# A change to a kernel

A Trainium2 kernel in Tile. Each change is traced through the code before it is run; then its result is given, and at the end why.

## The inputs

From the reference program:

~~~python
D_MODEL = 1024
BATCH = 1
SEQ = 2048
DEPTH = 2
D_MIX = D_MODEL
DN_HEADS = 4
DN_DK = 128
DN_DV = 128
DN_CONV = 4
DN_CHUNK = 64
DN_WIDTH = DN_HEADS * DN_DV
DN_KEY_WIDTH = DN_HEADS * DN_DK
GLA_HEADS = 4
GLA_DK = 64
GLA_DV = 128
GLA_GATE_RANK = 16
GLA_TAU = 16.0
GLA_CHUNK = 16
GLA_WIDTH = GLA_HEADS * GLA_DV
GLA_KEY_WIDTH = GLA_HEADS * GLA_DK
IN_SIZES = (DN_KEY_WIDTH, DN_KEY_WIDTH, DN_WIDTH,
            DN_WIDTH,
            DN_HEADS, DN_HEADS,
            GLA_KEY_WIDTH, GLA_KEY_WIDTH, GLA_WIDTH,
            GLA_WIDTH,
            GLA_GATE_RANK)
D_IN_PROJ = 3 * 512 + 512 + 4 + 4 + 256 + 256 + 512 + 512 + 16
DEEPNORM_ALPHA = (2.0 * DEPTH) ** 0.25
DEEPNORM_BETA = (8.0 * DEPTH) ** -0.25
NORM_EPS = 1e-6
kernel_name = "hymba_style_gdn_gla_deepnorm"
_drawn_inputs = setup_inputs
def setup_inputs(seed: int = 0) -> dict:
    key = jax.random.key(seed)
    ks = jax.random.split(key, 12)
    f32 = jnp.float32
    x = jax.random.normal(ks[0], (BATCH, SEQ, D_MODEL), f32)
    col_scale = jnp.concatenate([
        jnp.ones((2 * DN_KEY_WIDTH,), f32),
        jnp.full((DN_WIDTH,), DEEPNORM_BETA, f32),
        jnp.ones((DN_WIDTH + 2 * DN_HEADS + 2 * GLA_KEY_WIDTH,), f32),
        jnp.full((GLA_WIDTH,), DEEPNORM_BETA, f32),
        jnp.ones((GLA_WIDTH + GLA_GATE_RANK,), f32)])
    w_in = jax.random.normal(ks[1], (DEPTH, D_MODEL, D_IN_PROJ), f32) * (D_MODEL ** -0.5) * col_scale
    conv_w = jax.random.normal(ks[2], (DEPTH, DN_CONV, DN_KEY_WIDTH * 2 + DN_WIDTH), f32) * (DN_CONV ** -0.5)
    dn_a_log = jnp.log(jax.random.uniform(ks[3], (DEPTH, DN_HEADS), f32, 1.0, 16.0))
    dt = jnp.exp(jax.random.uniform(ks[4], (DEPTH, DN_HEADS), f32, math.log(1e-3), math.log(1e-1)))
    dn_dt_bias = dt + jnp.log(-jnp.expm1(-dt))
    gla_gate_w2 = jax.random.normal(ks[5], (DEPTH, GLA_GATE_RANK, GLA_KEY_WIDTH), f32) * (GLA_GATE_RANK ** -0.5)
    gla_gate_b = 0.1 * jax.random.normal(ks[6], (DEPTH, GLA_KEY_WIDTH), f32)
    dn_norm_g = 1.0 + 0.02 * jax.random.normal(ks[7], (DEPTH, DN_DV), f32)
    gla_norm_g = 1.0 + 0.02 * jax.random.normal(ks[8], (DEPTH, GLA_DV), f32)
    w_out = jax.random.normal(ks[9], (DEPTH, D_MIX, D_MODEL), f32) * (D_MIX ** -0.5) * DEEPNORM_BETA
    ln_g = 1.0 + 0.02 * jax.random.normal(ks[10], (DEPTH, D_MODEL), f32)
    ln_b = 0.02 * jax.random.normal(ks[11], (DEPTH, D_MODEL), f32)
    return {"x": x, "w_in": w_in, "conv_w": conv_w, "dn_a_log": dn_a_log,
            "dn_dt_bias": dn_dt_bias, "gla_gate_w2": gla_gate_w2, "gla_gate_b": gla_gate_b,
            "dn_norm_g": dn_norm_g, "gla_norm_g": gla_norm_g, "w_out": w_out,
            "ln_g": ln_g, "ln_b": ln_b}
def setup_inputs(seed=0):
    import zlib
    import numpy as np
    out = dict(_drawn_inputs(seed))
    spreads = {}
    factors = {'gla_gate_b': 5.837, 'dn_norm_g': 8.0, 'gla_norm_g': 8.0}
    for name, (base, spread) in spreads.items():
        noise = np.random.default_rng([zlib.crc32(name.encode()), seed]).standard_normal(out[name].shape)
        drawn = base * np.exp(spread * noise) if base else spread * noise
        out[name] = __import__('jax').numpy.asarray(drawn.astype(out[name].dtype))
    for name, factor in factors.items():
        out[name] = (out[name] * factor).astype(out[name].dtype)
    return out
~~~

## The kernel

This version passes the check below. Parts that the changes do not touch are left out, as marked.

~~~python
import math
from contextlib import ExitStack
from functools import partial
import concourse.bass as bass
import concourse.tile as tile
from concourse import mybir
from concourse._compat import with_exitstack
F32 = mybir.dt.float32
F32R = mybir.dt.float32r
U8 = mybir.dt.uint8
AF = mybir.ActivationFunctionType
ALU = mybir.AluOpType
AX = mybir.AxisListType
PSUM = bass.MemoryType.PSUM
DRAM = bass.MemoryType.DRAM
P = 128
D = 1024
KT = D // P
BLK = 512
NC = BLK // P
HALF = 1024
NB = HALF // BLK
NCH = HALF // P
EPS = 1e-6
TAU = 16.0
Q0, K0, V0, Z0, B0, GQ0, GK0, GV0, GZ0, GR0 = 0, 512, 1024, 1536, 2048, 2056, 2312, 2568, 3080, 3592
SLOTS = {"xt": 4, "wh": 3, "wl": 3, "wr": 2, "oT": 10, "kT": 3, "kd": 3, "dec": 2, "U": 2, "Nn": 2, "lf": 2, "g4": 4,
         "qT": 2, "vb": 2, "raw": 2, "y": 3, "o": 2, "cc": 4, "ncc": 2, "sk": 2, "rk": 4, "sqq": 2, "ssd": 2, "rsd": 2,
         "ssq": 2, "rs": 2, "edec": 2, "bst": 2, "bmv": 2, "rst": 2, "nb": 2, "U32": 2}
BANKS = {"pj": 2, "tr": 3, "ch": 2, "mg": 1}
LEVELS_BLOCK = (64, 32, 16)
LEVELS_MASK = (8, 4, 2, 1)
@with_exitstack
def hymba_trunk(ctx: ExitStack, tc, x, w_in, conv_w, dn_a_log, dn_dt_bias, gla_gate_w2, gla_gate_b,
# ... lines 35 to 40 left out
    cp = ctx.enter_context(tc.tile_pool(name="cp", bufs=1))
    sb = ctx.enter_context(tc.tile_pool(name="sb", bufs=2))
    ps = ctx.enter_context(tc.tile_pool(name="ps", bufs=2, space=PSUM))
    dr = ctx.enter_context(tc.tile_pool(name="dr", bufs=2, space=DRAM))
    uid = [0]
    def T(shape, tag, dt=F32):
        uid[0] += 1
        return sb.tile(shape, dt, tag=tag, name=f"{tag}_{uid[0]}", bufs=SLOTS.get(tag, 1))
    def PS(shape, tag):
        uid[0] += 1
        return ps.tile(shape, F32, tag=tag, name=f"{tag}_{uid[0]}", bufs=BANKS[tag])
    def C(shape, name, dt=F32):
        return cp.tile(shape, dt, tag=name, name=name)
    def small(w, tag):
        return T([P, w], tag)
    ident = C([P, P], "ident")
    tri = C([P, P], "tri")
    strict = C([P, P], "strict")
    ones = C([P, P], "ones")
# ... lines 60 to 66 left out
    mhalf = C([P, 8], "mhalf")
# ... lines 68 to 74 left out
    lmask = {}
# ... lines 76 to 89 left out
        lmask[s] = m
# ... lines 91 to 105 left out
    qpad = [C([P, NC, 2, 64], f"qpad{i}") for i in range(2)]
    for t in qpad:
        nc.gpsimd.memset(t, 0.0)
    cw = C([P, 48], "cw")
    cwh = C([P, 48], "cwh")
    gd = C([P, 1], "gd")
# ... lines 112 to 120 left out
    def bc(ap, n):
        return ap.unsqueeze(2).to_broadcast([ap.shape[0], ap.shape[1], n])
    def load_w(src, n_k, width_parts, k0=0):
        raw = T([P, n_k, sum(w for _, w in width_parts)], "wr")
        o = 0
        for c0, w in width_parts:
            nc.sync.dma_start(raw[:, :, o:o + w],
                              src[k0 * P:(k0 + n_k) * P, c0:c0 + w].rearrange("(k p) c -> p k c", p=P))
            o += w
        hi = T([P, n_k, o], "wh", F32R)
        nc.scalar.copy(hi, raw)
        lo = T([P, n_k, o], "wl", F32R)
        nc.vector.tensor_tensor(out=lo, in0=raw, in1=hi.bitcast(F32), op=ALU.subtract)
        return hi, lo
    def load_group(l, c0):
        return load_w(w_in[l], KT, [(c0, P)])
    later, anchor, tables = [], [], []
    def issue_after(ins, prev):
        tc.add_manual_dep(ins.ins, prev.ins.name,
                          mybir.DependencyInfo(mybir.DependencyClass.NoSync, mybir.DependencyReason.DATA),
                          reason="order")
    def run_later():
        while later:
            later.pop(0)()
    def proj_group(w, xtb):
        hi, lo = w
        xh, xl = xtb
        acc = PS([P, BLK], "pj")
        for k in range(KT):
            nc.tensor.matmul(acc, hi[:, k, :], xh[:, k, :], start=(k == 0), stop=False)
            nc.tensor.matmul(acc, hi[:, k, :], xl[:, k, :], start=False, stop=False)
        for k in range(KT):
            nc.tensor.matmul(acc, lo[:, k, :], xh[:, k, :], start=False, stop=(k == KT - 1))
        return acc
    def load_row(src, t):
        row = T([P, D], "g4")
        nc.sync.dma_start(row, src[t:t + P, :])
        return row
    def prep_xt(rows):
        hi = T([P, KT, BLK], "xt", F32R)
        lo = T([P, KT, BLK], "xt", F32R)
# ... lines 162 to 172 left out
    def layer_params(l):
        nc.gpsimd.memset(halo, 0.0)
        cwr = T([48, P], "Tb")
        nc.sync.dma_start(cwr, conv_w[l].rearrange("k (g p) -> (k g) p", p=P))
        pt = PS([P, 48], "tr")
        nc.tensor.transpose(pt, cwr, ident[:48, :48])
        nc.vector.tensor_copy(cw, pt)
        nc.vector.tensor_scalar(out=cwh, in0=cw, scalar1=0.5, scalar2=None, op0=ALU.mult)
        nc.sync.dma_start(gd, dn_norm_g[l].rearrange("(p o) -> p o", o=1))
        nc.sync.dma_start(gg, gla_norm_g[l].rearrange("(p o) -> p o", o=1))
        raw = T([50, 256], "Y")
        w2, bias = gla_gate_w2[l], gla_gate_b[l].rearrange("(o e) -> o e", o=1)
        for r, w in ((0, w2), (16, bias), (17, w2), (33, bias), (34, w2)):
# ... lines 186 to 194 left out
        nc.vector.tensor_scalar(out=nega, in0=nega, scalar1=-1.0, scalar2=None, op0=ALU.mult)
    def load_v(l, p, with_small, between=lambda: None):
        parts = [(GV0 + 256 * p, 256)]
        if with_small:
            parts += [(GR0, 16), (B0, 8)]
        ws = []
        for k0, n in (((0, 3), (3, 3), (6, 2)) if with_small else ((0, 4), (4, 4))):
            h, lo = load_w(w_in[l], n, parts, k0)
            between()
            ws += [(h[:, i, :], lo[:, i, :]) for i in range(n)]
        return ws
    def proj_v(ws, xtb, b, sm):
        wd = ws[0][0].shape[-1]
        v = T([P, NC, 256], "g4")
# ... lines 209 to 221 left out
    def dn_gates(sm):
        W = NCH * 4
# ... lines 224 to 234 left out
        nc.scalar.activation(e, e, AF.Exp, scale=-1.0)
# ... lines 236 to 250 left out
        row = T([W, P], "Tb")
        nc.vector.tensor_copy(row, pr)
        grow = dr.tile([NCH, 4, P], F32, tag="gr", name=f"gr_{uid[0]}", bufs=2)
        nc.sync.dma_start(grow.rearrange("c h t -> (c h) t"), row)
        return (beta, eg), (ngc, grow)
    def dn_decay(cums, n, decd):
        ngc, grow = cums
        h, b = divmod(n, NB)
        d = T([P, NC, P], "dec")
        nc.sync.dma_start(d, grow[b * NC:(b + 1) * NC, h, :].unsqueeze(0).to_broadcast([P, NC, P]))
        nc.gpsimd.affine_select(out=d, in_=d, pattern=[[0, NC], [1, P]], base=0, channel_multiplier=-1,
                                compare_op=ALU.is_ge, fill=-1e30)
        for c in range(NC):
            i = (b * NC + c) * 4 + h
            r = nc.scalar.activation(d[:, c, :], d[:, c, :], AF.Exp, bias=ngc[:, i:i + 1])
            if n == 0 and c == 0:
                issue_after(r, anchor[-1])
        nc.sync.dma_start(decd[n].rearrange("p (c t) -> p c t", c=NC), d)
    def gla_split(sm):
        hi, lo, gr = sm[:, :, 0:16], sm[:, :, 17:33], sm[:, :, 34:50]
        nc.scalar.copy(hi.bitcast(F32R), gr)
        nc.vector.tensor_tensor(out=lo, in0=gr, in1=hi, op=ALU.subtract)
        nc.vector.tensor_copy(gr, hi)
    def gla_gates(sm, p, b):
        pt = PS([50, NC, P], "tr")
# ... lines 276 to 282 left out
        nc.scalar.activation(a, pz, AF.Abs)
        issue_after(nc.scalar.activation(a, a, AF.Exp, scale=-1.0), tables[-1])
        nc.scalar.activation(a, a, AF.Ln, bias=1.0)
        nc.vector.scalar_tensor_tensor(out=a, in0=pz, scalar=0.0, in1=a, op0=ALU.min, op1=ALU.subtract)
        B = T([P, BLK], "lf")
        for c in range(NC):
            cs = slice(c * P, (c + 1) * P)
            nc.vector.tensor_tensor_scan(out=B[:, cs], data0=ones, data1=a[:, cs], initial=0.0,
                                         op0=ALU.mult, op1=ALU.add)
        return B
    def finish_head(o, gain):
        pt = PS([P, NC, P], "ch")
        for c in range(NC):
            tc.keep_in_program_order(nc.tensor.transpose(pt[:, c, :], o[:, c, :], ident))
        oT = T([P, BLK], "oT")
        nc.scalar.activation(oT, pt.rearrange("p c t -> p (c t)"), AF.Copy, scale=gain)
        return oT
    def gla_qk(pq, pk):
        qT = T([P, BLK], "qT")
        kT = T([P, BLK], "kT")
        nc.scalar.activation(qT, pq, AF.Copy, scale=0.125)
        nc.scalar.copy(kT, pk)
        return qT, kT
    def gla_block(p, qk, B, v, S):
        it = 1.0 / TAU
        qT, kT = qk
        B3 = B.rearrange("p (c t) -> p c t", c=NC)
        QE = T([P, BLK], "vb")
        EB = T([P, BLK], "y")
        anchor.append(nc.scalar.activation(EB, B, AF.Exp, scale=it))
        nc.vector.tensor_tensor(out=QE, in0=qT, in1=EB, op=ALU.mult)
        edec = small(NC, "edec")
        nc.vector.tensor_copy(edec, EB.rearrange("p (c t) -> p c t", c=NC)[:, :, P - 1])
        A = T([P, NC, 2, P], "g4")
        nc.gpsimd.memset(A, 0.0)
        banks = [PS([P, BLK], "tr") for _ in range(2)]
        d32 = [t[:, 0:256].rearrange("p (k c i) -> p k c i", k=2, c=NC) for t in banks]
        d64 = [t[0:64, 256:512].rearrange("p (c i) -> p c i", c=NC) for t in banks]
        for c in range(NC):
            for h in range(2):
                for j in range(0, P, 32):
                    r, cs = slice(64 * h, 64 * h + 64), slice(c * P + j, c * P + j + 32)
                    nc.tensor.matmul(d32[h][j:j + 32, 0, c, :], kT[r, cs], qT[r, cs], start=True, stop=True)
        def level(s):
            n = BLK // (2 * s)
            w = T([P, 515], "raw")[:, 0:BLK]
            w3 = w.rearrange("p (n t) -> p n t", n=n)
            Bn = B.rearrange("p (n t) -> p n t", n=n)
            nc.vector.tensor_tensor(out=w3, in0=Bn, in1=Bn[:, :, s - 1:s].to_broadcast([P, n, 2 * s]),
                                    op=ALU.subtract)
            nc.scalar.activation(w3[:, :, 0:s], w3[:, :, 0:s], AF.Exp, scale=-it)
            nc.scalar.activation(w3[:, :, s:], w3[:, :, s:], AF.Exp, scale=it)
            lv = T([P, BLK], "y")
            l3 = lv.rearrange("p (n t) -> p n t", n=n)
            nc.vector.tensor_tensor(out=l3[:, :, 0:s], in0=w3[:, :, 0:s],
                                    in1=kT.rearrange("p (n t) -> p n t", n=n)[:, :, 0:s], op=ALU.mult)
            nc.vector.tensor_tensor(out=l3[:, :, s:], in0=w3[:, :, s:],
                                    in1=qT.rearrange("p (n t) -> p n t", n=n)[:, :, s:], op=ALU.mult)
            return lv
        for s in LEVELS_BLOCK:
            lv = level(s)
            for c in range(NC):
                for h in range(2):
                    r = slice(64 * h, 64 * h + 64)
                    for j in range(0, P, 2 * s):
                        dst = (d64[h][:, c, :] if s == 64 else d32[h][j:j + s, 1, c, :] if s == 32
                               else d32[h][j:j + s, 0, c, s:])
                        nc.tensor.matmul(dst, lv[r, c * P + j:c * P + j + s], lv[r, c * P + j + s:c * P + j + 2 * s],
                                         start=True, stop=True)
        run_later()
        Ad = T([P, NC, 2, 32], "Y")
        for h in range(2):
            nc.scalar.copy(A[0:64, :, h, 64:128], d64[h])
            for j in (0, 64):
                nc.scalar.copy(A[j:j + 32, :, h, j + 32:j + 64], d32[h][j:j + 32, 1])
            nc.vector.tensor_tensor(out=Ad[:, :, h, :], in0=d32[h][:, 0], in1=m0.unsqueeze(1).to_broadcast([P, NC, 32]),
                                    op=ALU.mult)
        for s in LEVELS_MASK:
            n = BLK // (2 * s)
            q3 = qT.rearrange("p (n t) -> p n t", n=n)[:, :, s:]
            Bn = B.rearrange("p (n t) -> p n t", n=n)
            w = T([P, 515], "raw")[:, 0:BLK]
            if s > 1:
                w3 = w.rearrange("p (n t) -> p n t", n=n)
                nc.vector.tensor_tensor(out=w3, in0=Bn, in1=Bn[:, :, s - 1:s].to_broadcast([P, n, 2 * s]),
                                        op=ALU.subtract)
                nc.scalar.activation(w3[:, :, 0:s], w3[:, :, 0:s], AF.Exp, scale=-it)
                nc.scalar.activation(w3[:, :, s:], w3[:, :, s:], AF.Exp, scale=it)
                e3 = w3[:, :, s:]
                nc.vector.tensor_tensor(out=w3[:, :, 0:s], in0=w3[:, :, 0:s],
                                        in1=kT.rearrange("p (n t) -> p n t", n=n)[:, :, 0:s], op=ALU.mult)
                left = w
            else:
                e3 = w[:, 0:n].unsqueeze(2)
                nc.vector.tensor_tensor(out=e3, in0=Bn[:, :, 1:2], in1=Bn[:, :, 0:1], op=ALU.subtract)
                nc.scalar.activation(e3, e3, AF.Exp, scale=it)
                left = kT
            qp = qpad[s in (8, 2)]
            for h in range(2):
                r = slice(64 * h, 64 * h + 64)
                dst = qp[r, :, h, :].rearrange("p c (n s) -> p c n s", s=s)
                c4 = lambda t: t[r].rearrange("p (c n) s -> p c n s", c=NC)
                nc.vector.tensor_tensor(out=dst, in0=c4(e3), in1=c4(q3), op=ALU.mult)
            pl = PS([P, NC, 2, 16], "tr")
            for c in range(NC):
                for j in range(0, P, 32):
                    nc.tensor.matmul(pl[j:j + 32, c, :, :], left[:, c * P + j:c * P + j + 32],
                                     qp[:, c, :, j // 2:j // 2 + 16], start=True, stop=True)
            dst = Ad.rearrange("p c h (n t) -> p (c h) n t", t=2 * s)[:, :, :, s:]
            msk = lmask[s].rearrange("p (n s) -> p n s", s=s).unsqueeze(1).to_broadcast([P, 2 * NC, 16 // s, s])
            nc.vector.copy_predicated(dst, msk, pl.rearrange("p c h (n s) -> p (c h) n s", s=s))
        for j in range(0, P, 32):
            copy = nc.vector.tensor_copy if j % 64 else nc.scalar.copy
            copy(A[j:j + 32, :, :, j:j + 32], Ad[j:j + 32])
        KE = T([P, 515], "raw")[:, 0:BLK]
        nc.vector.tensor_tensor(out=KE.rearrange("p (c t) -> p c t", c=NC),
                                in0=B3[:, :, P - 1:P].to_broadcast([P, NC, P]), in1=B3, op=ALU.subtract)
        nc.scalar.activation(KE, KE, AF.Exp, scale=it)
        nc.vector.tensor_tensor(out=KE, in0=KE, in1=kT, op=ALU.mult)
        pt = PS([P, NC, P], "tr")
        for c in range(NC):
            nc.tensor.transpose(pt[:, c, :], KE[:, c * P:(c + 1) * P], ident)
        kend = T([P, NC, P], "kd")
        nc.scalar.copy(kend, pt)
        os_ = [T([P, NC, P], "o") for _ in range(2)]
        ssq = small(2 * NC, "ssq")
        for c in range(NC):
            cs = slice(c * P, (c + 1) * P)
            pn = PS([P, P], "mg")
            for h in range(2):
                r = slice(64 * h, 64 * h + 64)
                po = PS([P, P], "ch")
                nc.tensor.matmul(po, A[:, c, h, :], v[:, c, h * P:(h + 1) * P], start=True, stop=False)
                nc.tensor.matmul(po, QE[r, cs], S[r, :], start=False, stop=True)
                nc.scalar.activation(T([P, P], "sq", mybir.dt.bfloat16), po, AF.Square, scale=P ** -0.5, accum_out=ssq[:, 2 * c + h:2 * c + h + 1])
                nc.vector.tensor_copy(os_[h][:, c, :], po)
                nc.tensor.matmul(pn[r, :], kend[:, c, r], v[:, c, h * P:(h + 1) * P], start=True, stop=True)
            nc.vector.scalar_tensor_tensor(out=S, in0=S, scalar=edec[:, c:c + 1], in1=pn, op0=ALU.mult, op1=ALU.add)
            s2 = ssq[:, 2 * c:2 * c + 2]
            nc.vector.tensor_scalar(out=s2, in0=s2, scalar1=EPS, scalar2=None, op0=ALU.add)
            nc.gpsimd.tensor_tensor(out=s2, in0=s2, in1=mhalf[:, 0:2], op=ALU.pow)
            for h in range(2):
                nc.scalar.activation(os_[h][:, c, :], os_[h][:, c, :], AF.Copy, scale=ssq[:, 2 * c + h:2 * c + h + 1])
        return [(os_[h], gg) for h in range(2)]
    def conv_silu(acc, grp, dst_tag, by_tanh=False):
        raw = T([P, 515], "raw")
        nc.gpsimd.tensor_copy(raw[:, 0:3], halo[:, grp, :])
        nc.scalar.copy(raw[:, 3:515], acc)
        nc.gpsimd.tensor_copy(halo[:, grp, :], raw[:, 512:515])
        w = cwh if by_tanh else cw
        y = T([P, BLK], "y")
        nc.scalar.activation(y, acc, AF.Copy, scale=w[:, 36 + grp:37 + grp])
        for k in (2, 1, 0):
            nc.vector.scalar_tensor_tensor(out=y, in0=raw[:, k:k + BLK], scalar=w[:, 12 * k + grp:12 * k + grp + 1],
                                           in1=y, op0=ALU.mult, op1=ALU.add)
        dst = T([P, BLK], dst_tag)
        if by_tanh:
            nc.scalar.activation(dst, y, AF.Tanh)
            nc.vector.scalar_tensor_tensor(out=dst, in0=dst, scalar=1.0, in1=y, op0=ALU.add, op1=ALU.mult)
        else:
            nc.scalar.activation(dst, y, AF.Silu)
        return dst
    def transpose4(src):
        pt = PS([P, NC, P], "tr")
        for c in range(NC):
            nc.tensor.transpose(pt[:, c, :], src[:, c * P:(c + 1) * P], ident)
        return pt
    def sumsq4(pt, dst):
        for c in range(NC):
            nc.scalar.activation(T([P, P], "sq", mybir.dt.bfloat16), pt[:, c, :], AF.Square, accum_out=dst[:, c:c + 1])
    def diag4(Nb):
        return bass.AP(Nb.tensor, Nb.offset, [Nb.ap[0], (4 * 32 + 4, 8), (32, 4), (1, 4)])
    def dn_cols(gates, h, b):
        beta, eg = gates
        hs = lambda t: t.rearrange("p (c h) -> p c h", h=4)[:, b * NC:(b + 1) * NC, h]
        return hs(beta), eg.rearrange("p f (c h) -> p f c h", h=4)[:, :, b * NC:(b + 1) * NC, h]
    def dn_keys(l, h, b, wk, xtb, gates, decd):
        beta, eg = dn_cols(gates, h, b)
        dec = T([P, NC, P], "dec")
        nc.sync.dma_start(dec, decd[h * NB + b].rearrange("p (c t) -> p c t", c=NC))
        kT = conv_silu(proj_group(wk, xtb), 4 + h, "kT", h == 0 and b == 0)
        pt = transpose4(kT)
        sk = small(NC, "sk")
        sumsq4(pt, sk)
        nc.vector.tensor_scalar(out=sk, in0=sk, scalar1=EPS, scalar2=None, op0=ALU.add)
        kd = T([P, NC, P], "kd")
        nc.vector.tensor_tensor(out=kd, in0=pt, in1=bc(eg[:, 1], P), op=ALU.mult)
# ... lines 470 to 480 left out
        Nn = T([P, NC, P], "Nn")
# ... lines 482 to 491 left out
        nd = dr.tile([NC, P, 32], F32, tag="nd", name=f"nd_{l}_{h}_{b}_{uid[0]}", bufs=3)
# ... lines 493 to 495 left out
        V = T([P, 8, 4, 4], "V")
        nc.vector.tensor_copy(V, diag4(Nb))
        nc.gpsimd.memset(V.rearrange("p n j i -> p n (j i)")[:, :, 0:16:5], 1.0)
        t8 = T([P, 8, 2], "t8")
        def axpy(dst, a, m, w):
            nc.vector.tensor_tensor(out=t8[:, :, 0:w], in0=a, in1=m, op=ALU.mult)
            nc.vector.tensor_tensor(out=dst, in0=dst, in1=t8[:, :, 0:w], op=ALU.add)
# ... lines 503 to 507 left out
        for n in range(8):
            w, t4 = 4 * n, tinit[:, :, 4 * n:4 * n + 4]
            if n:
# ... lines 511 to 513 left out
                R = T([P, 4, 4], "R")
                nc.vector.tensor_reduce(R, tmp, axis=AX.X, op=ALU.add)
                nc.vector.tensor_tensor(out=R, in0=R, in1=t4, op=ALU.add)
            else:
                R = t4
# ... lines 519 to 523 left out
        ud = dr.tile([NC, 4, 8, 4, 32], F32, tag="ud", name=f"ud_{l}_{h}_{b}_{uid[0]}", bufs=3)
# ... lines 525 to 528 left out
    def dn_merge(keys):
        kT, kd, dec, cc, rk, Nn, U32 = keys
        U = T([P, NC, P], "U")
# ... lines 532 to 540 left out
        py = PS([P, NC, 32], "mg")
# ... lines 542 to 545 left out
        Y = T([P, NC, 64], "Y")[:, :, 0:32]
# ... lines 547 to 557 left out
        py = PS([P, NC, 64], "mg")
# ... lines 559 to 567 left out
    def dn_rest(h, b, wv, wq, xtb, gates, keys, S):
        kT, kd, dec, cc, rk = keys[0:5]
        _, eg = dn_cols(gates, h, b)
        pt = transpose4(conv_silu(proj_group(wv, xtb), 8 + h, "y"))
        vb = T([P, NC, P], "vb")
        nc.vector.tensor_tensor(out=vb, in0=pt, in1=bc(rk, P), op=ALU.mult)
        qT = conv_silu(proj_group(wq, xtb), h, "qT")
# ... lines 575 to 578 left out
        at = T([P, NC, P], "at")
# ... lines 580 to 584 left out
        U = dn_merge(keys)
        o = T([P, NC, P], "o")
        ssq = small(NC, "ssd")
        def scale_o(c):
            tc.keep_in_program_order(
                nc.scalar.activation(o[:, c, :], o[:, c, :], AF.Copy, scale=ssq[:, c:c + 1]))
        for c in range(NC):
# ... lines 592 to 616 left out
            s1 = ssq[:, c:c + 1]
            nc.vector.tensor_tensor(out=s1, in0=s1, in1=sq_[:, c:c + 1], op=ALU.add)
            nc.gpsimd.tensor_tensor(out=s1, in0=s1, in1=mhalf[:, 0:1], op=ALU.pow)
        scale_o(NC - 1)
        return o, gd
    def gate(w, xtb, get, by_tanh=False):
        acc = proj_group(w, xtb)
        oT = get()
        y = T([P, BLK], "y")
        if by_tanh:
            nc.scalar.activation(y, acc, AF.Tanh, scale=0.5)
            nc.vector.scalar_tensor_tensor(out=y, in0=y, scalar=1.0, in1=acc, op0=ALU.add, op1=ALU.mult)
            nc.vector.scalar_tensor_tensor(out=oT, in0=oT, scalar=0.5, in1=y, op0=ALU.mult, op1=ALU.mult)
        else:
            nc.scalar.activation(y, acc, AF.Silu)
            nc.vector.tensor_tensor(out=oT, in0=oT, in1=y, op=ALU.mult)
    def load_wo(l, n):
        hi = T([P, KT, BLK], "xt", F32R)
        lo = T([P, KT, BLK], "xt", F32R)
        for k in range(0, KT, 2):
            ks = slice(k, k + 2)
            raw = T([P, 2, BLK], "g4")
            nc.sync.dma_start(raw, w_out[l][k * P:(k + 2) * P, n * BLK:(n + 1) * BLK]
                              .rearrange("(k p) c -> p k c", p=P))
            nc.scalar.copy(hi[:, ks, :], raw)
            nc.vector.tensor_tensor(out=lo[:, ks, :], in0=raw, in1=hi[:, ks, :].bitcast(F32), op=ALU.subtract)
        return hi, lo
    def split_o(c, oTs, og):
        b, cs = c // NC, slice((c % NC) * P, (c % NC + 1) * P)
        oh = T([P, KT, P], "wh", F32R)
        ol = T([P, KT, P], "wl", F32R)
        gl = T([P, 4, P], "o")
        nc.sync.dma_start(gl, og[b][:, :, cs].rearrange("h p t -> p h t"))
        parts = [(slice(e, e + 1), oTs[e][b][:, cs].unsqueeze(1)) for e in range(4)] + [(slice(4, 8), gl)]
        for ks, src in parts:
            nc.scalar.copy(oh[:, ks, :], src)
            nc.vector.tensor_tensor(out=ol[:, ks, :], in0=src, in1=oh[:, ks, :].bitcast(F32), op=ALU.subtract)
        return oh, ol
    def out_half(o2, wo, n, y, st):
        (oh, ol), (wh, wl) = o2, wo
        acc = PS([P, BLK], "pj")
        for k in range(KT):
            nc.tensor.matmul(acc, oh[:, k, :], wh[:, k, :], start=(k == 0), stop=False)
            nc.tensor.matmul(acc, oh[:, k, :], wl[:, k, :], start=False, stop=False)
        for k in range(KT):
            nc.tensor.matmul(acc, ol[:, k, :], wh[:, k, :], start=False, stop=(k == KT - 1))
        nc.vector.scalar_tensor_tensor(out=y, in0=y, scalar=alpha, in1=acc, op0=ALU.mult, op1=ALU.add)
        nc.vector.bn_stats(st[:, n, :], y)
    def norm_rows(ys, st, lng, lnb, dst):
        mv = T([P, 2], "bmv")
        nc.vector.bn_aggr(mv, st)
        rst = small(1, "rst")
        nc.vector.tensor_scalar(out=rst, in0=mv[:, 1:2], scalar1=EPS, scalar2=None, op0=ALU.add)
        nc.gpsimd.tensor_tensor(out=rst, in0=rst, in1=mhalf[:, 0:1], op=ALU.pow)
        for n, y in enumerate(ys):
            nc.vector.scalar_tensor_tensor(out=y, in0=y, scalar=mv[:, 0:1], in1=lng[n], op0=ALU.subtract, op1=ALU.mult)
        for n, y in enumerate(ys):
            cs = slice(n * BLK, (n + 1) * BLK)
            nc.vector.scalar_tensor_tensor(out=y, in0=y, scalar=rst, in1=lnb[n], op0=ALU.mult, op1=ALU.add)
            nc.sync.dma_start(dst[:, cs], y)
    def out_proj(l, so, do, src, dst, oTs, og, wo, last):
        lng, lnb = [], []
        for dst_, src_, tag in ((lng, ln_g[l], "dec"), (lnb, ln_b[l], "Nn")):
# ... lines 680 to 697 left out
    cur = x[0]
    for l in range(depth):
        if l == depth - 1:
            nxt = out[0]
        else:
            nxt = [dr.tile([HALF, D], F32, tag=f"xs{i}", name=f"xs_{l}_{i}", bufs=1) for i in range(n_half)]
# ... lines 704 to 712 left out
        for hf in range(n_half):
            t0 = hf * HALF
            src, so = (cur, t0) if not isinstance(cur, list) else (cur[hf], 0)
            dst, do = (nxt, t0) if not isinstance(nxt, list) else (nxt[hf], 0)
            sm = T([P, NCH, 58], "sm")
            nc.gpsimd.memset(sm, 1.0)
            og = [dr.tile([4, P, BLK], F32, tag=f"og{b}", name=f"og_{l}_{hf}_{b}", bufs=2) for b in range(NB)]
            oTs = [[None] * NB for _ in range(4)]
            keys, wk = {}, {}
            def keys_of(n):
                h, b = divmod(n, NB)
                if h < 4:
                    if b == 0:
                        wk[h] = load_group(l, K0 + P * h)
                    keys[n] = dn_keys(l, h, b, wk[h], xt[b], gates, decd)
            xt, vt, lfs, qk, wqk, og_t = [], {}, {}, {}, {}, {}
            def gla_load(p, b):
                lfs[p, b] = gla_gates(sm, p, b)
                if b == 0:
                    wqk[p] = load_group(l, GQ0 + P * p), load_group(l, GK0 + P * p)
                qk[p, b] = gla_qk(*(proj_group(w, xt[b]) for w in wqk[p]))
            def gla(p, b):
                outs = gla_block(p, qk[p, b], lfs[p, b], vt[p, b], Sg[p])
                og_t[p, b] = [None, None]
                def finish(h):
                    og_t[p, b][h] = finish_head(*outs[h])
                later.extend([lambda: finish(0), lambda: finish(1)])
# ... lines 740 to 749 left out
            decd = dr.tile([4 * NB, P, BLK], F32, tag="decd", name=f"decd_{l}_{hf}", bufs=2)
# ... lines 751 to 763 left out
            gla_load(1, 1)
            for n in range(4, 4 * NB):
                dn_decay(cums, n, decd)
            keys_of(0)
            def gla_gate(e):
                w = load_group(l, GZ0 + P * e)
                for b in range(NB):
                    get = lambda: og_t[e // 2, b][e % 2]
                    gate(w, xt[b], get, e == 0)
                    nc.sync.dma_start(og[b][e], get())
            def dn_gate(hs, bs=range(NB)):
                for b in bs:
                    for h in hs:
                        if (h, "z") not in wk:
                            wk[h, "z"] = load_group(l, Z0 + P * h)
                        gate(wk[h, "z"], xt[b], lambda: oTs[h][b])
            gla_gate(0)
            gla(1, 1)
            gates_at = {0: (gla_gate, 1), 1: (gla_gate, 2), 2: (gla_gate, 3), 3: (dn_gate, [0]), 5: (dn_gate, [1])}
            def dn_finish(h, b, t):
                oTs[h][b] = finish_head(*t)
            for h in range(4):
                for b in range(NB):
# ... lines 787 to 801 left out
        cur = nxt
_INS = ["x", "w_in", "conv_w", "dn_a_log", "dn_dt_bias", "gla_gate_w2", "gla_gate_b", "dn_norm_g", "gla_norm_g",
        "w_out", "ln_g", "ln_b"]
def kernel(**inputs):
# ... lines 806 to 812 left out
    for name in _INS:
        a = _np.ascontiguousarray(inputs[name])
        arrays[f"in_{name}_dram"] = a
        args.append(nc.dram_tensor(f"in_{name}_dram", a.shape, _mybir.dt.from_np(a.dtype), kind="ExternalInput").ap())
    args.append(nc.dram_tensor("out_0_dram", inputs["x"].shape, F32, kind="ExternalOutput").ap())
# ... lines 818 to 822 left out
~~~

## The check

Each version is built for the chip and then run in the instruction-level simulator with its race detector on. The run must end, and the outputs must be finite and agree with the reference within bounds. A version can fail by a data race, a semaphore race, a deadlock, NaN or inf, wrong values, a read of memory that it has not written, or a refusal by the build. The simulator fills memory that was never written with NaN and refuses most reads of bytes that still belong to an earlier tile. Tile gives a tile its slot at its first write; tiles of one tag take their slots in the order in which the code first writes them, while other ready work may be reordered; a deadlock over slots is found when the kernel is built.

## Change 1, to the kernel above

~~~diff
--- before.py
+++ after.py
@@ -24,7 +24,7 @@
 EPS = 1e-6
 TAU = 16.0
 Q0, K0, V0, Z0, B0, GQ0, GK0, GV0, GZ0, GR0 = 0, 512, 1024, 1536, 2048, 2056, 2312, 2568, 3080, 3592
-SLOTS = {"xt": 4, "wh": 3, "wl": 3, "wr": 2, "oT": 10, "kT": 3, "kd": 3, "dec": 2, "U": 2, "Nn": 2, "lf": 2, "g4": 4,
+SLOTS = {"xt": 4, "wh": 3, "wl": 3, "wr": 2, "oT": 6, "kT": 3, "kd": 3, "dec": 2, "U": 2, "Nn": 2, "lf": 2, "g4": 4, "tt": 1, "lv": 2, "Sc": 3,
          "qT": 2, "vb": 2, "raw": 2, "y": 3, "o": 2, "cc": 4, "ncc": 2, "sk": 2, "rk": 4, "sqq": 2, "ssd": 2, "rsd": 2,
          "ssq": 2, "rs": 2, "edec": 2, "bst": 2, "bmv": 2, "rst": 2, "nb": 2, "U32": 2}
 BANKS = {"pj": 2, "tr": 3, "ch": 2, "mg": 1}
@@ -103,11 +103,10 @@
     for r in range(4):
         nc.vector.tensor_copy(tinit[:, r, :].rearrange("p (g r) -> p g r", r=4)[:, :, r], oh8)
     halo = C([P, 12, 3], "halo")
-    qpad = [C([P, NC, 2, 64], f"qpad{i}") for i in range(2)]
+    qpad = [C([P, 2, BLK], f"qpad{i}") for i in range(1)]
     for t in qpad:
         nc.gpsimd.memset(t, 0.0)
     cw = C([P, 48], "cw")
-    cwh = C([P, 48], "cwh")
     gd = C([P, 1], "gd")
     gg = C([P, 1], "gg")
     w2b = C([50, 256], "w2b", F32R)
@@ -134,7 +133,7 @@
         return hi, lo
     def load_group(l, c0):
         return load_w(w_in[l], KT, [(c0, P)])
-    later, anchor, tables = [], [], []
+    later, anchor, tables, silus = [], [], [], []
     def issue_after(ins, prev):
         tc.add_manual_dep(ins.ins, prev.ins.name,
                           mybir.DependencyInfo(mybir.DependencyClass.NoSync, mybir.DependencyReason.DATA),
@@ -177,7 +176,6 @@
         pt = PS([P, 48], "tr")
         nc.tensor.transpose(pt, cwr, ident[:48, :48])
         nc.vector.tensor_copy(cw, pt)
-        nc.vector.tensor_scalar(out=cwh, in0=cw, scalar1=0.5, scalar2=None, op0=ALU.mult)
         nc.sync.dma_start(gd, dn_norm_g[l].rearrange("(p o) -> p o", o=1))
         nc.sync.dma_start(gg, gla_norm_g[l].rearrange("(p o) -> p o", o=1))
         raw = T([50, 256], "Y")
@@ -263,8 +261,8 @@
         for c in range(NC):
             i = (b * NC + c) * 4 + h
             r = nc.scalar.activation(d[:, c, :], d[:, c, :], AF.Exp, bias=ngc[:, i:i + 1])
-            if n == 0 and c == 0:
-                issue_after(r, anchor[-1])
+            issue_after(r, anchor[-1])
+            anchor[-1] = r
         nc.sync.dma_start(decd[n].rearrange("p (c t) -> p c t", c=NC), d)
     def gla_split(sm):
         hi, lo, gr = sm[:, :, 0:16], sm[:, :, 17:33], sm[:, :, 34:50]
@@ -284,12 +282,19 @@
         issue_after(nc.scalar.activation(a, a, AF.Exp, scale=-1.0), tables[-1])
         nc.scalar.activation(a, a, AF.Ln, bias=1.0)
         nc.vector.scalar_tensor_tensor(out=a, in0=pz, scalar=0.0, in1=a, op0=ALU.min, op1=ALU.subtract)
-        B = T([P, BLK], "lf")
-        for c in range(NC):
-            cs = slice(c * P, (c + 1) * P)
-            nc.vector.tensor_tensor_scan(out=B[:, cs], data0=ones, data1=a[:, cs], initial=0.0,
-                                         op0=ALU.mult, op1=ALU.add)
-        return B
+        f = T([P, BLK], "lf")
+        anchor.append(nc.scalar.activation(f, a, AF.Exp, scale=1.0 / TAU))
+        return f
+    def span_decays(f):
+        t = T([P, BLK], "tt")
+        spans, o, prev = {1: f}, 0, f
+        for s in (2, 4, 8, 16, 32, 64, 128):
+            n = BLK // s
+            cur = t[:, o:o + n]
+            p2 = prev.rearrange("p (n t) -> p n t", t=2)
+            nc.gpsimd.tensor_tensor(out=cur, in0=p2[:, :, 0], in1=p2[:, :, 1], op=ALU.mult)
+            spans[s], o, prev = cur, o + n, cur
+        return spans
     def finish_head(o, gain):
         pt = PS([P, NC, P], "ch")
         for c in range(NC):
@@ -303,144 +308,125 @@
         nc.scalar.activation(qT, pq, AF.Copy, scale=0.125)
         nc.scalar.copy(kT, pk)
         return qT, kT
-    def gla_block(p, qk, B, v, S):
-        it = 1.0 / TAU
+    def gla_block(p, qk, f, v, S):
         qT, kT = qk
-        B3 = B.rearrange("p (c t) -> p c t", c=NC)
-        QE = T([P, BLK], "vb")
-        EB = T([P, BLK], "y")
-        anchor.append(nc.scalar.activation(EB, B, AF.Exp, scale=it))
-        nc.vector.tensor_tensor(out=QE, in0=qT, in1=EB, op=ALU.mult)
-        edec = small(NC, "edec")
-        nc.vector.tensor_copy(edec, EB.rearrange("p (c t) -> p c t", c=NC)[:, :, P - 1])
+        spans = span_decays(f)
+        edec = spans[P]
+        def double(k, q, s, kd, qd):
+            n = BLK // (2 * s)
+            sp = spans[s].rearrange("p (n t) -> p n t", t=2)
+            c = lambda t: t.rearrange("p (n t) -> p n t", n=n)
+            nc.vector.tensor_tensor(out=c(kd)[:, :, 0:s], in0=c(k)[:, :, 0:s],
+                                    in1=sp[:, :, 1:2].to_broadcast([P, n, s]), op=ALU.mult)
+            nc.scalar.copy(c(kd)[:, :, s:], c(k)[:, :, s:])
+            for r, d in qd:
+                nc.vector.tensor_tensor(out=c(d)[:, :, s:], in0=c(q)[r, :, s:],
+                                        in1=sp[r, :, 0:1].to_broadcast([r.stop - r.start, n, s]), op=ALU.mult)
+                nc.scalar.copy(c(d)[:, :, 0:s], c(q)[r, :, 0:s])
+        qs = T([P, BLK], "y")
+        nc.vector.tensor_tensor(out=qs, in0=qT, in1=f, op=ALU.mult)
+        lv = {1: (kT, qs)}
+        tags = {2: "y", 4: "Nn", 8: "U", 16: "raw", 32: "vb", 64: "lv"}
+        for s in (1, 2, 4, 8, 16, 32):
+            t = tags[2 * s]
+            kn, qn = (T([P, 515], t)[:, 0:BLK] for _ in range(2))  if t == "raw" else (T([P, BLK], t) for _ in range(2))
+            double(*lv[s], s, kn, [(slice(0, P), qn)])
+            lv[2 * s] = kn, qn
+        KE = T([P, BLK], "at")
+        QE = qpad[0]
+        double(*lv[64], 64, KE, [(slice(64 * h, 64 * h + 64), QE[64 * h:64 * h + 64, h, :]) for h in range(2)])
+        pt = PS([P, NC, P], "tr")
+        for c in range(NC):
+            first = nc.tensor.transpose(pt[:, c, :], KE[:, c * P:(c + 1) * P], ident)
+        kend = T([P, NC, P], "kd")
+        nc.scalar.copy(kend, pt)
         A = T([P, NC, 2, P], "g4")
         nc.gpsimd.memset(A, 0.0)
         banks = [PS([P, BLK], "tr") for _ in range(2)]
+        pl = PS([P, 4, NC, 2, 16], "tr")
         d32 = [t[:, 0:256].rearrange("p (k c i) -> p k c i", k=2, c=NC) for t in banks]
         d64 = [t[0:64, 256:512].rearrange("p (c i) -> p c i", c=NC) for t in banks]
-        for c in range(NC):
-            for h in range(2):
-                for j in range(0, P, 32):
-                    r, cs = slice(64 * h, 64 * h + 64), slice(c * P + j, c * P + j + 32)
-                    nc.tensor.matmul(d32[h][j:j + 32, 0, c, :], kT[r, cs], qT[r, cs], start=True, stop=True)
-        def level(s):
-            n = BLK // (2 * s)
-            w = T([P, 515], "raw")[:, 0:BLK]
-            w3 = w.rearrange("p (n t) -> p n t", n=n)
-            Bn = B.rearrange("p (n t) -> p n t", n=n)
-            nc.vector.tensor_tensor(out=w3, in0=Bn, in1=Bn[:, :, s - 1:s].to_broadcast([P, n, 2 * s]),
-                                    op=ALU.subtract)
-            nc.scalar.activation(w3[:, :, 0:s], w3[:, :, 0:s], AF.Exp, scale=-it)
-            nc.scalar.activation(w3[:, :, s:], w3[:, :, s:], AF.Exp, scale=it)
-            lv = T([P, BLK], "y")
-            l3 = lv.rearrange("p (n t) -> p n t", n=n)
-            nc.vector.tensor_tensor(out=l3[:, :, 0:s], in0=w3[:, :, 0:s],
-                                    in1=kT.rearrange("p (n t) -> p n t", n=n)[:, :, 0:s], op=ALU.mult)
-            nc.vector.tensor_tensor(out=l3[:, :, s:], in0=w3[:, :, s:],
-                                    in1=qT.rearrange("p (n t) -> p n t", n=n)[:, :, s:], op=ALU.mult)
-            return lv
+        rows = [slice(64 * h, 64 * h + 64) for h in range(2)]
+        pn = PS([P, NC, P], "mg")
+        chain = [None]
+        def small_mm(*a):
+            m = nc.tensor.matmul(*a, start=True, stop=True)
+            if chain[0] is not None:
+                issue_after(m, chain[0])
+            chain[0] = m
+        for c in range(NC):
+            for h, r in enumerate(rows):
+                small_mm(pn[r, c, :], kend[:, c, r], v[:, c, h * P:(h + 1) * P])
         for s in LEVELS_BLOCK:
-            lv = level(s)
+            kl, ql = lv[s]
             for c in range(NC):
-                for h in range(2):
-                    r = slice(64 * h, 64 * h + 64)
-                    for j in range(0, P, 2 * s):
+                for j in range(0, P, 2 * s):
+                    for h, r in enumerate(rows):
+                        o = c * P + j
                         dst = (d64[h][:, c, :] if s == 64 else d32[h][j:j + s, 1, c, :] if s == 32
                                else d32[h][j:j + s, 0, c, s:])
-                        nc.tensor.matmul(dst, lv[r, c * P + j:c * P + j + s], lv[r, c * P + j + s:c * P + j + 2 * s],
-                                         start=True, stop=True)
+                        if s == 16:
+                            small_mm(d32[h][j:j + 32, 0, c, :], kT[r, o:o + 32], qT[r, o:o + 32])
+                        small_mm(dst, kl[r, o:o + s], ql[r, o + s:o + 2 * s])
+        for m, s in enumerate(LEVELS_MASK):
+            kl, ql = lv[s]
+            for c in range(NC):
+                for j in range(0, P, 32):
+                    for h, r in enumerate(rows):
+                        o = c * P + j
+                        qh = ql[r, o:o + 32].rearrange("p (n t) -> p n t", t=2 * s)[:, :, s:]
+                        small_mm(pl[j:j + 32, m, c, h, :].rearrange("p (n t) -> p n t", t=s), kl[r, o:o + 32], qh)
         run_later()
+        Sall = [S] + [T([P, P], "Sc") for _ in range(NC - 1)]
         Ad = T([P, NC, 2, 32], "Y")
+        for c in range(NC - 1):
+            nc.vector.scalar_tensor_tensor(out=Sall[c + 1], in0=Sall[c], scalar=edec[:, c:c + 1], in1=pn[:, c, :],
+                                           op0=ALU.mult, op1=ALU.add)
         for h in range(2):
             nc.scalar.copy(A[0:64, :, h, 64:128], d64[h])
             for j in (0, 64):
                 nc.scalar.copy(A[j:j + 32, :, h, j + 32:j + 64], d32[h][j:j + 32, 1])
             nc.vector.tensor_tensor(out=Ad[:, :, h, :], in0=d32[h][:, 0], in1=m0.unsqueeze(1).to_broadcast([P, NC, 32]),
                                     op=ALU.mult)
-        for s in LEVELS_MASK:
-            n = BLK // (2 * s)
-            q3 = qT.rearrange("p (n t) -> p n t", n=n)[:, :, s:]
-            Bn = B.rearrange("p (n t) -> p n t", n=n)
-            w = T([P, 515], "raw")[:, 0:BLK]
-            if s > 1:
-                w3 = w.rearrange("p (n t) -> p n t", n=n)
-                nc.vector.tensor_tensor(out=w3, in0=Bn, in1=Bn[:, :, s - 1:s].to_broadcast([P, n, 2 * s]),
-                                        op=ALU.subtract)
-                nc.scalar.activation(w3[:, :, 0:s], w3[:, :, 0:s], AF.Exp, scale=-it)
-                nc.scalar.activation(w3[:, :, s:], w3[:, :, s:], AF.Exp, scale=it)
-                e3 = w3[:, :, s:]
-                nc.vector.tensor_tensor(out=w3[:, :, 0:s], in0=w3[:, :, 0:s],
-                                        in1=kT.rearrange("p (n t) -> p n t", n=n)[:, :, 0:s], op=ALU.mult)
-                left = w
-            else:
-                e3 = w[:, 0:n].unsqueeze(2)
-                nc.vector.tensor_tensor(out=e3, in0=Bn[:, :, 1:2], in1=Bn[:, :, 0:1], op=ALU.subtract)
-                nc.scalar.activation(e3, e3, AF.Exp, scale=it)
-                left = kT
-            qp = qpad[s in (8, 2)]
-            for h in range(2):
-                r = slice(64 * h, 64 * h + 64)
-                dst = qp[r, :, h, :].rearrange("p c (n s) -> p c n s", s=s)
-                c4 = lambda t: t[r].rearrange("p (c n) s -> p c n s", c=NC)
-                nc.vector.tensor_tensor(out=dst, in0=c4(e3), in1=c4(q3), op=ALU.mult)
-            pl = PS([P, NC, 2, 16], "tr")
-            for c in range(NC):
-                for j in range(0, P, 32):
-                    nc.tensor.matmul(pl[j:j + 32, c, :, :], left[:, c * P + j:c * P + j + 32],
-                                     qp[:, c, :, j // 2:j // 2 + 16], start=True, stop=True)
+        for m, s in enumerate(LEVELS_MASK):
             dst = Ad.rearrange("p c h (n t) -> p (c h) n t", t=2 * s)[:, :, :, s:]
             msk = lmask[s].rearrange("p (n s) -> p n s", s=s).unsqueeze(1).to_broadcast([P, 2 * NC, 16 // s, s])
-            nc.vector.copy_predicated(dst, msk, pl.rearrange("p c h (n s) -> p (c h) n s", s=s))
+            nc.vector.copy_predicated(dst, msk, pl[:, m].rearrange("p c h (n s) -> p (c h) n s", s=s))
         for j in range(0, P, 32):
             copy = nc.vector.tensor_copy if j % 64 else nc.scalar.copy
             copy(A[j:j + 32, :, :, j:j + 32], Ad[j:j + 32])
-        KE = T([P, 515], "raw")[:, 0:BLK]
-        nc.vector.tensor_tensor(out=KE.rearrange("p (c t) -> p c t", c=NC),
-                                in0=B3[:, :, P - 1:P].to_broadcast([P, NC, P]), in1=B3, op=ALU.subtract)
-        nc.scalar.activation(KE, KE, AF.Exp, scale=it)
-        nc.vector.tensor_tensor(out=KE, in0=KE, in1=kT, op=ALU.mult)
-        pt = PS([P, NC, P], "tr")
-        for c in range(NC):
-            nc.tensor.transpose(pt[:, c, :], KE[:, c * P:(c + 1) * P], ident)
-        kend = T([P, NC, P], "kd")
-        nc.scalar.copy(kend, pt)
+        ssq = small(2 * NC, "ssq")
+        po = [PS([P, 2, 2, P], "ch") for _ in range(2)]
+        for c in range(NC):
+            for h in range(2):
+                d = po[c // 2][:, c % 2, h, :]
+                nc.tensor.matmul(d, A[:, c, h, :], v[:, c, h * P:(h + 1) * P], start=True, stop=False)
+                nc.tensor.matmul(d, QE[:, h, c * P:(c + 1) * P], Sall[c], start=False, stop=True)
+                nc.scalar.activation(T([P, P], "sq", mybir.dt.bfloat16), d, AF.Square, scale=P ** -0.5,
+                                     accum_out=ssq[:, 2 * c + h:2 * c + h + 1])
+        nc.vector.scalar_tensor_tensor(out=S, in0=Sall[NC - 1], scalar=edec[:, NC - 1:NC], in1=pn[:, NC - 1, :],
+                                       op0=ALU.mult, op1=ALU.add)
+        nc.vector.tensor_scalar(out=ssq, in0=ssq, scalar1=EPS, scalar2=None, op0=ALU.add)
+        nc.gpsimd.tensor_tensor(out=ssq, in0=ssq, in1=mhalf, op=ALU.pow)
         os_ = [T([P, NC, P], "o") for _ in range(2)]
-        ssq = small(2 * NC, "ssq")
-        for c in range(NC):
-            cs = slice(c * P, (c + 1) * P)
-            pn = PS([P, P], "mg")
+        for c in range(NC):
             for h in range(2):
-                r = slice(64 * h, 64 * h + 64)
-                po = PS([P, P], "ch")
-                nc.tensor.matmul(po, A[:, c, h, :], v[:, c, h * P:(h + 1) * P], start=True, stop=False)
-                nc.tensor.matmul(po, QE[r, cs], S[r, :], start=False, stop=True)
-                nc.scalar.activation(T([P, P], "sq", mybir.dt.bfloat16), po, AF.Square, scale=P ** -0.5, accum_out=ssq[:, 2 * c + h:2 * c + h + 1])
-                nc.vector.tensor_copy(os_[h][:, c, :], po)
-                nc.tensor.matmul(pn[r, :], kend[:, c, r], v[:, c, h * P:(h + 1) * P], start=True, stop=True)
-            nc.vector.scalar_tensor_tensor(out=S, in0=S, scalar=edec[:, c:c + 1], in1=pn, op0=ALU.mult, op1=ALU.add)
-            s2 = ssq[:, 2 * c:2 * c + 2]
-            nc.vector.tensor_scalar(out=s2, in0=s2, scalar1=EPS, scalar2=None, op0=ALU.add)
-            nc.gpsimd.tensor_tensor(out=s2, in0=s2, in1=mhalf[:, 0:2], op=ALU.pow)
-            for h in range(2):
-                nc.scalar.activation(os_[h][:, c, :], os_[h][:, c, :], AF.Copy, scale=ssq[:, 2 * c + h:2 * c + h + 1])
+                nc.scalar.activation(os_[h][:, c, :], po[c // 2][:, c % 2, h, :], AF.Copy,
+                                     scale=ssq[:, 2 * c + h:2 * c + h + 1])
         return [(os_[h], gg) for h in range(2)]
-    def conv_silu(acc, grp, dst_tag, by_tanh=False):
+    def conv_silu(acc, grp, dst_tag):
         raw = T([P, 515], "raw")
         nc.gpsimd.tensor_copy(raw[:, 0:3], halo[:, grp, :])
         nc.scalar.copy(raw[:, 3:515], acc)
         nc.gpsimd.tensor_copy(halo[:, grp, :], raw[:, 512:515])
-        w = cwh if by_tanh else cw
+        w = cw
         y = T([P, BLK], "y")
         nc.scalar.activation(y, acc, AF.Copy, scale=w[:, 36 + grp:37 + grp])
         for k in (2, 1, 0):
             nc.vector.scalar_tensor_tensor(out=y, in0=raw[:, k:k + BLK], scalar=w[:, 12 * k + grp:12 * k + grp + 1],
                                            in1=y, op0=ALU.mult, op1=ALU.add)
         dst = T([P, BLK], dst_tag)
-        if by_tanh:
-            nc.scalar.activation(dst, y, AF.Tanh)
-            nc.vector.scalar_tensor_tensor(out=dst, in0=dst, scalar=1.0, in1=y, op0=ALU.add, op1=ALU.mult)
-        else:
-            nc.scalar.activation(dst, y, AF.Silu)
+        issue_after(nc.scalar.activation(dst, y, AF.Silu), silus[-1])
         return dst
     def transpose4(src):
         pt = PS([P, NC, P], "tr")
@@ -460,7 +446,7 @@
         beta, eg = dn_cols(gates, h, b)
         dec = T([P, NC, P], "dec")
         nc.sync.dma_start(dec, decd[h * NB + b].rearrange("p (c t) -> p c t", c=NC))
-        kT = conv_silu(proj_group(wk, xtb), 4 + h, "kT", h == 0 and b == 0)
+        kT = conv_silu(proj_group(wk, xtb), 4 + h, "kT")
         pt = transpose4(kT)
         sk = small(NC, "sk")
         sumsq4(pt, sk)
@@ -619,17 +605,12 @@
             nc.gpsimd.tensor_tensor(out=s1, in0=s1, in1=mhalf[:, 0:1], op=ALU.pow)
         scale_o(NC - 1)
         return o, gd
-    def gate(w, xtb, get, by_tanh=False):
+    def gate(w, xtb, get):
         acc = proj_group(w, xtb)
         oT = get()
         y = T([P, BLK], "y")
-        if by_tanh:
-            nc.scalar.activation(y, acc, AF.Tanh, scale=0.5)
-            nc.vector.scalar_tensor_tensor(out=y, in0=y, scalar=1.0, in1=acc, op0=ALU.add, op1=ALU.mult)
-            nc.vector.scalar_tensor_tensor(out=oT, in0=oT, scalar=0.5, in1=y, op0=ALU.mult, op1=ALU.mult)
-        else:
-            nc.scalar.activation(y, acc, AF.Silu)
-            nc.vector.tensor_tensor(out=oT, in0=oT, in1=y, op=ALU.mult)
+        issue_after(nc.scalar.activation(y, acc, AF.Silu), silus[-1])
+        nc.vector.tensor_tensor(out=oT, in0=oT, in1=y, op=ALU.mult)
     def load_wo(l, n):
         hi = T([P, KT, BLK], "xt", F32R)
         lo = T([P, KT, BLK], "xt", F32R)
@@ -645,9 +626,10 @@
         b, cs = c // NC, slice((c % NC) * P, (c % NC + 1) * P)
         oh = T([P, KT, P], "wh", F32R)
         ol = T([P, KT, P], "wl", F32R)
-        gl = T([P, 4, P], "o")
+        gl = T([P, 6, P], "g4")
         nc.sync.dma_start(gl, og[b][:, :, cs].rearrange("h p t -> p h t"))
-        parts = [(slice(e, e + 1), oTs[e][b][:, cs].unsqueeze(1)) for e in range(4)] + [(slice(4, 8), gl)]
+        parts = [(slice(0, 2), gl[:, 0:2]), (slice(4, 8), gl[:, 2:6])]
+        parts += [(slice(e, e + 1), oTs[e][b][:, cs].unsqueeze(1)) for e in (2, 3)]
         for ks, src in parts:
             nc.scalar.copy(oh[:, ks, :], src)
             nc.vector.tensor_tensor(out=ol[:, ks, :], in0=src, in1=oh[:, ks, :].bitcast(F32), op=ALU.subtract)
@@ -716,7 +698,7 @@
             dst, do = (nxt, t0) if not isinstance(nxt, list) else (nxt[hf], 0)
             sm = T([P, NCH, 58], "sm")
             nc.gpsimd.memset(sm, 1.0)
-            og = [dr.tile([4, P, BLK], F32, tag=f"og{b}", name=f"og_{l}_{hf}_{b}", bufs=2) for b in range(NB)]
+            og = [dr.tile([6, P, BLK], F32, tag=f"og{b}", name=f"og_{l}_{hf}_{b}", bufs=2) for b in range(NB)]
             oTs = [[None] * NB for _ in range(4)]
             keys, wk = {}, {}
             def keys_of(n):
@@ -764,22 +746,27 @@
             gla_load(1, 1)
             for n in range(4, 4 * NB):
                 dn_decay(cums, n, decd)
-            keys_of(0)
+            silus.append(nc.scalar.preload_act_table_set("silu_and_others"))
+            issue_after(silus[-1], anchor[-1])
             def gla_gate(e):
                 w = load_group(l, GZ0 + P * e)
                 for b in range(NB):
                     get = lambda: og_t[e // 2, b][e % 2]
-                    gate(w, xt[b], get, e == 0)
-                    nc.sync.dma_start(og[b][e], get())
+                    gate(w, xt[b], get)
+                    nc.sync.dma_start(og[b][2 + e], get())
             def dn_gate(hs, bs=range(NB)):
                 for b in bs:
                     for h in hs:
                         if (h, "z") not in wk:
                             wk[h, "z"] = load_group(l, Z0 + P * h)
                         gate(wk[h, "z"], xt[b], lambda: oTs[h][b])
+                        if h < 2:
+                            nc.sync.dma_start(og[b][h], oTs[h][b])
             gla_gate(0)
+            gla_gate(1)
             gla(1, 1)
-            gates_at = {0: (gla_gate, 1), 1: (gla_gate, 2), 2: (gla_gate, 3), 3: (dn_gate, [0]), 5: (dn_gate, [1])}
+            keys_of(0)
+            gates_at = {1: (gla_gate, 2), 2: (gla_gate, 3), 3: (dn_gate, [0]), 5: (dn_gate, [1])}
             def dn_finish(h, b, t):
                 oTs[h][b] = finish_head(*t)
             for h in range(4):
~~~

### Trace

1. Hunks, in order.
- SLOTS: "oT" 10→6; adds "tt" 1, "lv" 2, "Sc" 3.
- `qpad` becomes one [P,2,BLK] constant, zeroed once; `cwh` removed.
- `silus` list added; `dn_decay` chains every Exp on `anchor[-1]`.
- `gla_gates` returns `f` ("lf"); `span_decays` writes "tt" on GpSimd.
- `gla_block` rewritten: `lv` levels on tags y, y, Nn, U, raw, vb, lv; `KE` on "at"; `pt`, `banks`, `pl` on "tr"; `pn` on "mg"; `po` on "ch"; chained `small_mm`; `Sall` on "Sc".
- `conv_silu` and `gate`: Silu only, ordered after `silus[-1]`.
- `split_o`: `gl` [P,6,P] on "g4"; `og` grows to 6 rows.
- Main loop: table preload; `gla_gate(1)` moves before `gla(1, 1)`, `keys_of(0)` after it; DN heads 0, 1 stored to `og`.

2. SBUF. A [P,BLK] fp32 slot is 2048 B per partition. Changes: "oT" −8192, "tt" +2048, "lv" +4096, "Sc" +1536; `qpad` goes from 2×2048 to 1×4096; `cwh` −192; "edec" goes. Net about −700 B. `gl` is 3072 B, within the 4096 B of "g4". "Nn", "U", "at" and "vb" already hold 2048 B tiles. Space does not grow.

3. `span_decays`: n = 256, 128, 64, 32, 16, 8, 4, offsets 0, 256, 384, 448, 480, 496, 504, end 508 ≤ 512. Each level reads the previous one on the same partitions, all in SBUF. `spans[128]` is [P,4], the full-chunk product, equal to the old `edec`.

4. Values of `double`. At s=1, `qs` = q·f and k is bare. Going to 2s, the first half of k is multiplied by the second half's span, `sp[:, :, 1:2]`, and the second half of q by the first half's span, `sp[r, :, 0:1]`. So q carries decay from block start through t, and k from t+1 to block end. For the pair (left block, right block) the product is exp(B_j − B_i), as before. All factors are at most 1, so nothing overflows. `QE[:, h, :]` is written only on rows 64h..64h+63; the other rows keep the memset zero, so the K=128 matmul with `Sall[c]` picks head h.

5. SBUF slots in `gla_block`. "y": `qs`, `kn`, `qn` are 3 of 3, read until the mask matmuls. "Nn", "U", "raw", "vb" and "lv" take 2 of 2 each. `run_later` calls `finish_head`, which uses only "ch" and "oT". Earlier "y" users in `gate` end at their multiply. Earlier holders of these tags in dn_merge and out_proj are left out. No cycle shows in the printed lines.

6. PSUM slots. "tr" has 3 slots for `pt`, `banks[0]`, `banks[1]`, `pl`. `pt` is released by `nc.scalar.copy(kend, pt)`, and the first `small_mm` reads `kend`, so `pl` gets the third slot. `pl` is 4·4·2·16 = 512 fp32, one bank. `pn` is 512 fp32, one bank. `po` takes 2 of 2 "ch" slots after `run_later`, and the Copy activations free them.

7. Bank writes of `d32`/`d64`. The order is c, j, h. Head h reads `kl[r]`, with r = 0:64 or 64:128, which is its row tile, and writes `banks[h]`. Each row tile has its own bank. At s=16 the diagonal 32×32 comes first and the off-diagonal write to `[j:j+16, 0, c, 16:]` second, both start=True, and matmuls complete in program order per the Trainium skill, "TensorE: Matmul & The Clock Gate". This closes.

8. `pn`: `small_mm(pn[r, c, :], kend[:, c, r], v[...])`. The operands span all 128 partitions, so the row tile is the same for both heads; only the output partitions differ. These are column tiles into one bank on disjoint partitions, which is allowed.

9. `pl`. Do two row tiles write one bank × quadrant? Trips of `small_mm(pl[j:j + 32, m, c, h, :]..., kl[r, o:o + 32], qh)`:
- m=0 (s=8), c=0, j=0, h=0: operands on partitions 0–63, output partitions 0–31, columns 0–15.
- Next instruction, h=1: operands on partitions 64–127, output partitions 0–31, columns 16–31, same bank.
- Middle, m=2, c=1, j=64: quadrant 2, columns 288–303, then 304–319.
- Last, m=3, c=3, j=96: quadrant 3, columns 480–495, then 496–511.
Every pair is row tile (0, j) then (64, j), with 16 fp32 columns each, into one bank and quadrant, back to back. The old code used `left[:, ...]` on 128 partitions with a zero-padded `qp`, so it had one row tile; that padding is gone here.

10. Does anything separate the pair? The only link is `issue_after(m, chain[0])`, a `NoSync` edge, which fixes queue order and adds no semaphore. Queue order does not keep matmuls of distinct row groups apart: they run concurrently, starting about 4 ns apart. Tile gives two TensorE instructions queue order only, which does not cover row tiles. The Trainium skill, "PSUM — Partial Sum Buffer", states that different row tiles may not access one bank at once, that software must synchronise them, and that such writes, from row tiles of one tiling mode into one bank × quadrant, raise the collision error at 4 or more fp32 columns. The first pair of the first `gla_block` is a PSUM bank conflict, and the chain forces the two into adjacent positions on every schedule.

11. `po`. The group is A·v (start=True), then QE·S, both K=128. With `QE[:, h, ...]` there is one row tile. A start=True clears the bank's bits, not its data; four groups share a bank in disjoint columns. The matmul pairs are not chained by `issue_after`. Group (c, 1) cannot start between the two matmuls of (c, 0): it shares the bank with the Square read of (c, 0), which Tile serialises, and that read follows (c, 0)'s second matmul. This closes.

12. `S` is read by the c=0 matmuls as `Sall[0]` and written last; Tile tracks the write-after-read. `ssq` has all 8 columns written, and `mhalf` is [P,8].

13. "oT" with 6 slots, and the moved `gla_gate(1)`. It reads `og_t[0, b][1]`, which is set by `run_later` in earlier blocks whose calls are left out. After `gla_gate(0)` and `gla_gate(1)` the p=0 tiles are freed; `gla(1, 1)` finishes (1,0), 2 tiles, and (1,1), 2 more, is finished by the next `run_later`. DN heads 0 and 1 now leave through `og[b][h]`; heads 2 and 3 keep 4 tiles until `split_o`. The peak depends on lines 787–801, which are left out. `og` rows 0–1 map to k 0–1 and rows 2–5 to k 4–7, matching `2 + e`.

14. `silus[-1]` is first used in `gla_gate(0)`, after the append. The preload follows `anchor[-1]`, the last decay Exp, which depends on no Silu. Whether the builder accepts the set name, the Trainium skill does not say.

15. Weighing. Values, space and the printed slot use close. A build stop over "oT" slots or the preload call would come earlier, but nothing printed shows one. The `pl` writes of steps 9–10 are certain on every schedule: adjacent matmuls from row tiles 0 and 64 into one bank × quadrant with only a NoSync edge between them. The forecast is a PSUM bank conflict in the first `gla_block`.

Verdict before the run: it fails with a data race (chance of passing: 14 in 100).

### Result

The version failed with a data race.

~~~text
PsumBankConflict: PSUM bank conflict (core 0): PE WRITE(tr_105_735) and the earlier PE WRITE(tr_105_735) both use PSUM bank 0, partitions 0-31, and nothing orders them: the earlier instruction is PE instruction #446 and engine PE is only synchronized with PE instructions through #344. PSUM collision: two Tensor Engine matmuls from different row tiles (stationary operands at SBUF partitions 0 and 64, tiling mode 64x32) write the same PSUM bank quadrant (partitions 0-31 and 0-31) without ordering. The PE array runs different row tiles of one tiling mode concurrently; on trn2 this is NRT error 1004 (PSUM_COLLISION) at 4 or more fp32 columns per matmul and silently wrong sums at 1-2 columns.
Prior Instruction I-833 :  PE Matmult out=[dt.float32@tr_105_735_set:[[512, 32], [1, 16]]] in=[dt.float32@U_92_694_set+8:[[512, 64], [16, 2], [1, 8]], dt.float32@U_91_693_set:[[512, 64], [1, 32]]] start_tensor_calc=True stop_tensor_calc=True tile_size=(64, 32) tile_position=(0, 0) 
Current Instruction I-834 :  PE Matmult out=[dt.float32@tr_105_735_set+16:[[512, 32], [1, 16]]] in=[dt.float32@U_92_694_set+32776:[[512, 64], [16, 2], [1, 8]], dt.float32@U_91_693_set+32768:[[512, 64], [1, 32]]] start_tensor_calc=True stop_tensor_calc=True tile_size=(64, 32) tile_position=(64, 0) 
~~~

## Trying a fix

Steps 9 and 10 of the trace found this fault: `tr_105_735` is `pl`, and I-833 and I-834 are its first `h` pair, with operands at SBUF partitions 0 and 64, columns 0-15 and 16-31, partitions 0-31. Each head needs its own bank for all mask levels.

~~~diff
--- before.py
+++ after.py
@@ -344,5 +344,5 @@
         nc.gpsimd.memset(A, 0.0)
         banks = [PS([P, BLK], "tr") for _ in range(2)]
-        pl = PS([P, 4, NC, 2, 16], "tr")
+        pl = [PS([P, 4, NC, 16], tag) for tag in ("tr", "ch")]
         d32 = [t[:, 0:256].rearrange("p (k c i) -> p k c i", k=2, c=NC) for t in banks]
         d64 = [t[0:64, 256:512].rearrange("p (c i) -> p c i", c=NC) for t in banks]
@@ -376,5 +376,5 @@
                         o = c * P + j
                         qh = ql[r, o:o + 32].rearrange("p (n t) -> p n t", t=2 * s)[:, :, s:]
-                        small_mm(pl[j:j + 32, m, c, h, :].rearrange("p (n t) -> p n t", t=s), kl[r, o:o + 32], qh)
+                        small_mm(pl[h][j:j + 32, m, c, :].rearrange("p (n t) -> p n t", t=s), kl[r, o:o + 32], qh)
         run_later()
         Sall = [S] + [T([P, P], "Sc") for _ in range(NC - 1)]
@@ -390,7 +390,8 @@
                                     op=ALU.mult)
         for m, s in enumerate(LEVELS_MASK):
-            dst = Ad.rearrange("p c h (n t) -> p (c h) n t", t=2 * s)[:, :, :, s:]
-            msk = lmask[s].rearrange("p (n s) -> p n s", s=s).unsqueeze(1).to_broadcast([P, 2 * NC, 16 // s, s])
-            nc.vector.copy_predicated(dst, msk, pl[:, m].rearrange("p c h (n s) -> p (c h) n s", s=s))
+            msk = lmask[s].rearrange("p (n s) -> p n s", s=s).unsqueeze(1).to_broadcast([P, NC, 16 // s, s])
+            for h in range(2):
+                dst = Ad[:, :, h, :].rearrange("p c (n t) -> p c n t", t=2 * s)[:, :, :, s:]
+                nc.vector.copy_predicated(dst, msk, pl[h][:, m].rearrange("p c (n s) -> p c n s", s=s))
         for j in range(0, P, 32):
             copy = nc.vector.tensor_copy if j % 64 else nc.scalar.copy
~~~

Head 0 now writes a "tr" bank and head 1 a "ch" bank, so row tiles 0 and 64 never share one; each tile holds 256 fp32 columns and the total stays 8 banks. `finish_head` and `po` wait for the "ch" slot until `copy_predicated`, which depends on neither, so no cycle shows. The main risk is a later fault in the left-out loop, such as the six "oT" slots or the order of `run_later`. Chance of passing: 66 in 100.

The patched version passed the check.

The run confirms that one bank per head cures the fault; the patched version was not run on a chip. "Each head needs its own bank" is too strong: zero-padded 128-partition operands would also do. "`finish_head` and `po` wait for the "ch" slot" is too wide: "ch" has two slots and `pl[1]` holds one. The patch keeps that slot until the last `copy_predicated`, and the four mask copies become eight.

## Why change 1 failed

The deciding rule is in the Trainium skill, "PSUM — Partial Sum Buffer": different row tiles of one tiling mode must not write one bank × quadrant unsynchronised, and from 4 fp32 columns up this raises error 1004. Each mask matmul writes 16, so a chip would be harmed too. Before the change the zero-padded `qp` protected these lines: `left[:, ...]` and `qp` span 128 partitions, which makes one row tile for both heads.

The trace in hindsight. Steps 9 and 10 decided it. Step 10 overstates one point, which step 15 repeats: the chain fixes the order of the pair but does not force the two to be adjacent, since other ready matmuls may be placed between them; the missing synchronisation is enough for the fault. Step 11 holds: four groups share each `po` tile, and Tile serialises the Square read with the matmuls of the same bank. Steps 5, 13 and 14 rested on left-out lines or the builder. The build accepted six "oT" slots and the preload, and the patched version keeps those lines and `po` unchanged.

To carry over. When matmuls take operands from partitions 0–63 and 64–127 separately, as after a change that drops zero padding, check that no two row tiles write one bank and quadrant without synchronisation between them. A PSUM tile for each row tile is the simple way to ensure this. A `NoSync` edge fixes queue order only and does not keep two row tiles apart in one bank × quadrant.
